# A change to a kernel

A Trainium2 kernel in Tile. Each change is traced through the code before it is run; then its result is given, and at the end why.

## The inputs

From the reference program:

~~~python
D_MODEL = 1024
BATCH = 1
SEQ = 1024
DEPTH = 1
N_M = 4
HD_M = 128
MW = N_M * HD_M
MLSTM_CHUNK = 128
CONV_W = 5
N_A = 4
HD_A = 64
AW = N_A * 2 * HD_A
D_MIX = MW + AW
Q_BLOCK = 128
REL_BUCKETS = 32
REL_MAX_DIST = 128
D_FF = 4 * D_MODEL
EPS = 1e-6
C_QK_M = 0
C_V_M = 2 * MW
C_O_M = 3 * MW
C_G = 4 * MW
C_Q_A = C_G + 4 * N_M
C_K_A = C_Q_A + AW
C_V_A = C_K_A + AW
D_IN = C_V_A + AW
kernel_name = 'hybrid_mlstm_diffattn_block'
_drawn_inputs = setup_inputs
def setup_inputs(seed: int = 0) -> dict:
    key = jax.random.key(seed)
    ks = jax.random.split(key, 20)
    f32 = jnp.float32
    nrm = lambda k, s, sc: jax.random.normal(k, s, f32) * sc
    forget_base = jnp.array([0.0, 1.0, 0.0, 1.0], f32)[:, None] * jnp.linspace(3.0, 6.0, N_M, dtype=f32)[None, :]
    return {
        'x': nrm(ks[0], (BATCH, SEQ, D_MODEL), 1.0),
        'norm1_g': 1.0 + nrm(ks[1], (DEPTH, D_MODEL), 0.02),
        'w_in': nrm(ks[2], (DEPTH, D_MODEL, D_IN), D_MODEL ** -0.5),
        'conv_w': nrm(ks[3], (DEPTH, CONV_W, 2 * MW), CONV_W ** -0.5),
        'conv_b': nrm(ks[4], (DEPTH, 2 * MW), 0.01),
        'gate_b': forget_base[None] + nrm(ks[5], (DEPTH, 4, N_M), 0.1),
        'mlstm_norm_g': 1.0 + nrm(ks[6], (DEPTH, MW), 0.02),
        'q_norm_g': 1.0 + nrm(ks[7], (DEPTH, HD_A), 0.02),
        'k_norm_g': 1.0 + nrm(ks[8], (DEPTH, HD_A), 0.02),
        'lambdas': nrm(ks[9], (DEPTH, 4, HD_A), 0.1),
        'diff_norm_g': 1.0 + nrm(ks[10], (DEPTH, AW), 0.02),
        'rel_bias': nrm(ks[11], (REL_BUCKETS, N_A), 0.5),
        'w_out': nrm(ks[12], (DEPTH, D_MIX, D_MODEL), D_MIX ** -0.5),
        'norm2_g': 1.0 + nrm(ks[13], (DEPTH, D_MODEL), 0.02),
        'w_ff1': nrm(ks[14], (DEPTH, D_MODEL, D_FF), D_MODEL ** -0.5),
        'w_ff2': nrm(ks[15], (DEPTH, D_FF, D_MODEL), D_FF ** -0.5),
    }
def setup_inputs(seed=0):
    import zlib
    import numpy as np
    out = dict(_drawn_inputs(seed))
    spreads = {}
    factors = {'conv_b': 8.0,
     'mlstm_norm_g': 7.942,
     'q_norm_g': 5.437,
     'k_norm_g': 5.831,
     'lambdas': 5.165,
     'diff_norm_g': 5.466,
     'norm2_g': 3.322}
    for name, (base, spread) in spreads.items():
        noise = np.random.default_rng([zlib.crc32(name.encode()), seed]).standard_normal(out[name].shape)
        drawn = base * np.exp(spread * noise) if base else spread * noise
        out[name] = __import__('jax').numpy.asarray(drawn.astype(out[name].dtype))
    for name, factor in factors.items():
        out[name] = (out[name] * factor).astype(out[name].dtype)
    return out
~~~

## The kernel

This version passes the check below. Parts that the changes do not touch are left out, as marked.

~~~python
import heapq
import math
from contextlib import ExitStack, nullcontext
import concourse.bass as bass
import concourse.tile as tile
from concourse import mybir
from concourse._compat import with_exitstack
from concourse.masks import make_identity
F32 = mybir.dt.float32
F32R = mybir.dt.float32r
AF = mybir.ActivationFunctionType
ALU = mybir.AluOpType
# ... lines 13 to 24 left out
N_PAIR = N_FF // 2
# ... lines 26 to 47 left out
        before = [set() for _ in jobs]
        after = [set() for _ in jobs]
# ... lines 50 to 76 left out
        latest, at, t = [None] * n, {}, 4.9
# ... lines 78 to 121 left out
def hybrid_block_kernel(ctx: ExitStack, tc: tile.TileContext, xT, xR, w_v, w_k, w_c, w_va, w_qg, w_o, w_1, w_2, w_2q, vec, rel, outT):
# ... lines 123 to 136 left out
    g_dram = [[tc.dram_tile([2, P, HB], F32, name=f"g_dram{i}_{j}") for j in range(N_PAIR // 2)] for i in range(7)]
# ... lines 138 to 215 left out
    for name, slots, ctx2 in (("wpool2", (0, 1), w2ctx), ("wpool3", (2, 3, 4), wctx)):
# ... lines 217 to 228 left out
    def wstage(name, lo_eng, n=1024):
        hi, lo, raw = w_tiles(name, n)
        def load(src, at, n):
            sl = slice(at, at + n)
            nc.sync.dma_start(raw[:, sl], src[:, sl])
            with issued():
                nc.scalar.activation(hi[:, sl], raw[:, sl], AF.Copy)
            lo_eng.tensor_tensor(lo[:, sl], raw[:, sl], hi[:, sl].bitcast(F32), op=ALU.subtract)
# ... lines 237 to 250 left out
    with tc.tile_pool(reuse_waits="tile", name="ps0", bufs=1, space=PSUM) as ps0:
# ... lines 252 to 255 left out
        H1, H2 = slice(0, HB), slice(HB, S)
# ... lines 257 to 272 left out
        stp.tile([P, 32], F32, name="above")
# ... lines 274 to 300 left out
        def hi(dst, x, reads, writes, g=None, both=True, d=1.0):
# ... lines 302 to 309 left out
            if both:
# ... lines 311 to 320 left out
        def split(dst, x, at, name, g=None, both=True):
            hi(dst, x, [at], [name + "h"], g, both)
# ... lines 323 to 338 left out
        def room(name, slots):
            for i, slot in enumerate(slots):
                def f(i=i, slot=slot):
                    h, l = w_both(slot, f"{name}_{i}")
                    for y in range(2):
                        sl = slice(y * HB, (y + 1) * HB)
                        W[name, 2 * i + y] = h[:, sl], l[:, sl]
# ... lines 346 to 348 left out
        def wsplit2(name, slots, j, x, at, first=False):
# ... lines 350 to 357 left out
        def product(to, a, an, name, slots, start, stop, first=False):
            for j, t in turn:
# ... lines 360 to 363 left out
                def f(j=j, t=t):
                    tt = slice(t * P, (t + 1) * P)
# ... lines 366 to 393 left out
        K0, K1, T1, T2, T3, V1, T4 = (0, 1), (2, 3), (0, 1), (2, 3), (4, 0), (1, 2), (4, 3)
# ... lines 395 to 436 left out
        room("t2", T2)
        for j in range(4):
            split(lambda j=j: A21[j], lambda j=j: hs[j], f"h{j}", f"C{j}")
            wsplit2("t2", T2, j, lambda j=j: kr[j], f"kr{j}")
        for i in range(2):
            add_in([], [f"kr{2 * i}", f"kr{2 * i + 1}"], lambda i=i: kt[i][:, 0:S], lambda i=i: w_k[2 + i], 512, ["n2"])
        product("X", A21, "C", "t2", T2, False, False)
# ... lines 444 to 524 left out
        for i, slot in enumerate((0, 1, 2, 4)):
# ... lines 526 to 608 left out
    def when(t, f, *args):
        heapq.heappush(table, (t + moved.get(len(made), 0.0), len(made), f, args))
        made.append(t)
# ... lines 612 to 616 left out
    def proj(src, name):
# ... lines 618 to 620 left out
        for half in range(2):
            sl = slice(half * HB, (half + 1) * HB)
            for k in range(KT):
                kk = slice(k * P, (k + 1) * P)
                mm3(p[:, sl], whi[:, kk], wlo[:, kk], hhi[k][:, sl], hlo[k][:, sl], k == 0, k == KT - 1)
# ... lines 626 to 704 left out
    def gates():
# ... lines 706 to 708 left out
        it = gp.tile([64, P], F32, name="it")
# ... lines 710 to 732 left out
        dirs = ((slice(0, 32), 1), (slice(32, 64), -1))
        for rows, st in dirs:
            nc.vector.tensor_tensor_scan(b[rows, ::st], ft[rows, ::st], zero[rows, ::st], 0.0, op0=ALU.add, op1=ALU.add)
        nc.vector.tensor_tensor(u, it, b, op=ALU.subtract)
# ... lines 737 to 741 left out
        for (rows, _), at in zip(dirs, (P - 1, 0)):
# ... lines 743 to 783 left out
        for (rows, _), at in zip(dirs, (P - 1, 0)):
# ... lines 785 to 804 left out
    halves = (slice(0, 256), slice(256, N_HALF))
# ... lines 806 to 809 left out
    for t in range(NC):
        if t < NC - 1:
# ... lines 812 to 817 left out
            for n, (k, a, j) in enumerate((k, a, j) for k, a in blocks for j in range(2)):
                tt = slice(a * P, (a + 1) * P)
# ... lines 820 to 855 left out
    O = dict(
# ... lines 857 to 859 left out
        U1=14.66, T0=20.54, T1=20.55, T2=20.56, T3=20.58, T4=20.59, T5=20.6, T6=20.61, T7=20.63, N0=21.75, N1=22.64,
# ... lines 861 to 926 left out
    def mlstm(h, q, k, at):
# ... lines 928 to 959 left out
        def keys(g):
# ... lines 961 to 965 left out
            for i in range(4):
                c = 4 * g + i
                for d in range(2):
                    if c < NC - 1 if d == 0 else c > 0:
                        sl = slice(i * P, (i + 1) * P)
                        act(kt[:, d, sl], pk[:, sl], AF.Copy, scale=wcol[:, idx(d, c) : idx(d, c) + 1])
        def state(c):
# ... lines 973 to 978 left out
            sl = slice(i * P, (i + 1) * P)
            for d in range(d0, d1):
                nc.tensor.matmul(pd[:, d, :], kt[:, d, sl], va[:, c, :], start=True, stop=True)
# ... lines 982 to 999 left out
        def scores(g):
            ps = psM.tile([P, HB], F32, tag="sA", name=f"ps{h}{g}")
            for i in range(4):
                sl = slice((4 * g + i) * P, (4 * g + i + 1) * P)
                nc.tensor.matmul(ps[:, i * P : (i + 1) * P], k[0][:, sl], q[0][:, sl], start=True, stop=True)
# ... lines 1005 to 1011 left out
        def sums(c):
# ... lines 1013 to 1016 left out
            sl = slice(i * P, (i + 1) * P)
            pt = psM.tile([P, 2, 129], F32, tag="tot", name=f"tot{h}{c}")
            for d in range(2):
                inter = (c > 0) if d == 0 else (c < NC - 1)
                nc.tensor.matmul(pt[:, d, :], e[:, d, sl], va[:, c, :], start=True, stop=not inter)
                if inter:
                    nc.tensor.matmul(pt[:, d, :], qs[:, d, sl], st[:, c, d, :], start=False, stop=True)
# ... lines 1024 to 1091 left out
    def rows(tp):
# ... lines 1093 to 1104 left out
        for j, k, some in turn:
            t = 2 * tp + j
            tt = slice(t * P, (t + 1) * P)
# ... lines 1108 to 1120 left out
    def columns(x):
        PJ[x] = p = psA.tile([P, S], F32, tag="pj", name=f"pj_c{x}")
        for half in range(2):
            sl = slice(half * HB, (half + 1) * HB)
            for k in range(KT):
                kk = slice(k * P, (k + 1) * P)
                mm3(p[:, sl], W[x][0][:, kk], W[x][1][:, kk], hhi[k][:, sl], hlo[k][:, sl], k == 0, k == KT - 1)
# ... lines 1128 to 1146 left out
    tpool = bctx.enter_context(tc.tile_pool(reuse_waits="tile", name="tpool", bufs=1, side="right"))
# ... lines 1148 to 1152 left out
    psB = psctx.enter_context(tc.tile_pool(reuse_waits="tile", name="psB", bufs=1, space=PSUM))
    for tag, bufs in (("pl", 2), ("pav", 1), ("pw", 1)):
        psB.tile([P, S if tag == "pl" else HB], F32, tag=tag, name=f"{tag}_first", bufs=bufs)
# ... lines 1156 to 1172 left out
        hd.toe = tpool.tile([P, NTOE], F32, tag="toe", name=f"toe{half}{h}", bufs=2)
        first = h * 2048 + 128 * (4 - 4 * half)
        nc.sync.dma_start(hd.toe, bass.AP(tensor=bt_dram.tensor, offset=bt_dram.offset + first, ap=[[1, P], [1, NTOE]]))
# ... lines 1176 to 1179 left out
    def att_logits(it, m):
        h, qi, qb, hd = it.h, it.qi, it.qb, it.head
        if m == 0:
            it.sm = tpool.tile([P, 32], F32, tag="sm", name=f"sm{qb}{h}", bufs=4)
            it.l = {}
            it.pl = [psB.tile([P, S], F32, tag="pl", name=f"pl{qb}{h}{x}", bufs=2) for x in range(2)]
            for kh in range(2):
                sl = slice(kh * HB, (kh + 1) * HB)
                for n, (i, j) in enumerate(((0, 0), (1, 0), (0, 1))):
                    for x in range(2):
                        r = slice(x * 64, x * 64 + 64)
                        nc.tensor.matmul(
                            it.pl[x][:, sl], hd.q[r, i, qi * P : (qi + 1) * P], hd.kk[r, j, sl], start=n == 0, stop=n == 2
                        )
        it.l[m] = lt = tpool.tile([P, S], F32, tag=f"l{m}", name=f"l{qb}{h}{m}", bufs=3)
# ... lines 1195 to 1199 left out
        lt, sm = it.l[m], it.sm
        nc.scalar.activation(lt, lt, AF.Exp, bias=sm[:, m : m + 1], scale=-1.0, accum_out=sm[:, 2 + m : 3 + m])
    def att_weights(it):
        sm = it.sm
# ... lines 1204 to 1207 left out
        it.a = a = it.l[0]
        nc.vector.scalar_tensor_tensor(a, it.l[1], rc, a, op0=ALU.mult, op1=ALU.add)
        it.pa, it.ats = {}, {}
    def att_across(it, j2):
        it.pa[j2] = pa = psB.tile([P, HB], F32, tag="pa", name=f"pa{it.qb}{it.h}{j2}", bufs=2)
# ... lines 1213 to 1215 left out
        it.ats[j2] = at = tpool.tile([P, HB], F32, tag="at", name=f"at{it.qb}{it.h}{j2}", bufs=4)
# ... lines 1217 to 1219 left out
        it.pav = psB.tile([P, HB], F32, tag=tag, name=f"pav{it.qb}{it.h}")
# ... lines 1221 to 1223 left out
    def att_square(it):
        sm = it.sm
        it.on = tpool.tile([P, P], F32, tag="on", name=f"on{it.qb}{it.h}", bufs=6)
        nc.scalar.activation(it.on, it.pav[:, 0:P], AF.Square, accum_out=sm[:, 5:6])
    def att_root(it):
        sm = it.sm
        nc.gpsimd.tensor_tensor(sm[:, 7:8], sm[:, 5:6], sm[:, 6:7], op=ALU.add)
        rsqrt(sm[:, 7:8], sm[:, 7:8], 1)
    def att_unit(it):
        nc.vector.tensor_scalar(it.on, it.pav[:, 0:P], it.sm[:, 7:8], None, op0=ALU.mult)
    def att_turn(items, V):
        h, half = items[0].h, items[0].half
        po = psB.tile([P, HB], F32, tag="pw" if (half, h) == (0, 2) else "pav", name=f"pt{half}{h}")
        for it in items:
            nc.tensor.transpose(po[:, it.qi * P : (it.qi + 1) * P], it.on, ident)
# ... lines 1239 to 1244 left out
        nc.vector.scalar_tensor_tensor(
            mv[:, 1], V["pr"], dg[:, it.h : it.h + 1], mv[:, 0].bitcast(F32), op0=ALU.mult, op1=ALU.subtract
        )
    def load_mix(half):
        for h in range(NH):
            mix[half][h] = opool.tile([P, 2, HB], F32R, tag=f"mix{h}", name=f"mix{half}{h}")
            nc.gpsimd.dma_start(mix[half][h], mx_dram[h][half])
    r2, acc = {}, {}
    def row_norms(half):
        pc = psF.tile([P, HB], F32, tag="q2", name=f"pr2{half}")
        for t in range(4):
            nc.tensor.matmul(pc[:, t : t + 1], acc[half][:, t * P : (t + 1) * P], ones[:, 0:1], start=True, stop=True)
        rc = mpool2.tile([P, 4], F32, tag="rc", name=f"rc2{half}")
        nc.vector.tensor_scalar(rc, pc[:, 0:4], D * EPS, None, op0=ALU.add)
        rsqrt(rc, rc, 4)
        yield
        p = psF.tile([P, HB], F32, tag="q3", name=f"pb2{half}")
        for t in range(4):
            nc.tensor.matmul(p[:, t * P : (t + 1) * P], rc[:, t : t + 1].to_broadcast([P, P]), ident, start=True, stop=True)
        r2[half] = mpool2.tile([P, HB], F32, tag=("v", "w")[half], name=f"r2{half}")
        nc.vector.tensor_copy(r2[half], p)
    order = ExitStack()
    order.enter_context(tc.manual_schedule(engines={E.PE, E.DVE, E.Activation, E.Pool, E.SP}))
    A = dict(
        G0=-0.05, G1=0.219, E0=0.984, E1=1.396, W=1.626, A0=2.667, A1=2.819, C0=2.714, C1=2.824, P=3.534, SQ=3.666,
        RS=3.676, ON=3.783, TU=4.131, TH=4.141, TL=4.177, LD=-2.901, LV=-1.095, PF=-4, PS=1.015, PE=0.388, PT=1.671,
        PB=1.957, PW=-3.566, PH=-2.613, PL=-1.973, PX=-0.258, SW=15.195, OF=18.423, OS=0.979, OE=0.323, OQ=0.587,
        OA=1.385, OW=-3.888, OH=-2.551, OL=-2.267, HF=34.3, HS=0.375, LM=33, HE=0.3, HQ=0.415, HA=0.425, HW=-1.4,
        HH=-0.861, HL=-0.4, HX=-3.083, S2=35.3, N0=36.2, N1=36.9, XN=37.278, XD=0.78, XH=1.108, XL=1.118, WN=37.523,
        WD=0.8, WL=0.227, RE=35.494,
    )
    clock[0] = -99.0
    def split_ahead(tiles, src, lo_eng, t, pre, floor=-99.0):
        T = {}
        def room():
            T[0] = tiles()
            nc.sync.dma_start(T[0][2][:, 0:1024], src)
        def hi():
            act(T[0][0][:, 0:1024], T[0][2][:, 0:1024], AF.Copy)
        def lo():
            h, l, raw = T[0]
            lo_eng.tensor_tensor(l[:, 0:1024], raw[:, 0:1024], h[:, 0:1024].bitcast(F32), op=ALU.subtract)
        floor = max(floor, A["SW"] + 0.01 if pre in "OH" else -99.0)
        when(max(t + A[pre + "W"], floor), room)
        when(max(t + A[pre + "H"], floor), hi)
        when(max(t + A[pre + "L"], floor), lo)
        return T
    def gate_pieces():
        w_at = [A["PF"] + 4 * h * A["PS"] for h in range(NH)]
        for h in range(NH):
            T = gate_w[h] if h < 2 else split_ahead(lambda h=h: w_tiles(f"o{h}"), w_c[8 + h], nc.gpsimd, w_at[h], "P")
            for g in range(2):
                gate_unit(h, g, T, w_at[h] + 2 * g * A["PS"])
    def gate_unit(h, g, T, t):
        sl = slice(g * HB, (g + 1) * HB)
        V = {}
        def part(k0):
            if k0 == 0:
                tag, bufs = ("pa", 2) if (h, g) == (0, 1) else ("pw", 1)
                V["p"] = psB.tile([P, HB], F32, tag=tag, name=f"po{h}{g}", bufs=bufs)
            for k in range(k0, k0 + 4):
                kt = slice(k * P, (k + 1) * P)
                mm3(V["p"], T[0][0][:, kt], T[0][1][:, kt], hhi[k][:, sl], hlo[k][:, sl], k == 0, k == KT - 1)
        def room():
            V["mf"] = spool.tile([P, HB], F32, tag="mf", name=f"mfo{h}{g}")
            nc.sync.dma_start(V["mf"], mf_dram[h][g])
        def out():
            V["so"] = spool.tile([P, HB], F32, tag="so", name=f"so{h}{g}")
            nc.vector.tensor_tensor(V["so"], V["p"], rb[:, sl], op=ALU.mult)
            nc.scalar.activation(V["so"], V["so"], AF.Tanh, scale=0.5)
        def gate():
            nc.vector.scalar_tensor_tensor(V["so"], V["so"], 1.0, V["mf"], op0=ALU.add, op1=ALU.mult)
        def both():
            mm = spool.tile([P, 2, HB], F32R, tag="mm", name=f"mm{h}{g}")
            nc.scalar.activation(mm[:, 0], V["so"], AF.Copy)
            nc.gpsimd.tensor_tensor(mm[:, 1], V["so"], mm[:, 0].bitcast(F32), op=ALU.subtract)
            nc.gpsimd.dma_start(mx_dram[h][g], mm.bitcast(F32))
        s = A["PS"]
        when(t + A["PX"], room)
        when(t, part, 0)
        when(t + s, part, 4)
        when(t + s + A["PE"], out)
        when(t + s + A["PT"], gate)
        when(t + s + A["PB"], both)
    def swap():
        nonlocal ypool, yq, y, cctx, opool
        spctx.close()
        w2ctx.close()
        actx.close()
        ypool = ctx.enter_context(tc.tile_pool(reuse_waits="tile", name="ypool", bufs=1))
        yq = [[ypool.tile([P, 2, HB], F32, tag=f"y0_{j}", name=f"y0_{j}") for j in range(KT // 2)]]
        y = [[yq[0][n // 2][:, n % 2] for n in range(KT)]]
        cctx = ExitStack()
        opool = cctx.enter_context(tc.tile_pool(reuse_waits="tile", name="opool", bufs=1))
        mix[1][NH:] = [opool.tile([P, 2, HB], F32R, name=f"mix1{NH + h}") for h in range(NH)]
        load_mix(0)
    ypool = yq = y = cctx = opool = None
    def w_out(n, half=0):
        raw = opool.tile([P, 1024], F32, tag="raw", name=f"raw_wo{half}{n}", bufs=2)
        hi = opool.tile([P, 1024], F32R, tag="woh", name=f"hi_wo{half}{n}", bufs=3)
        return hi, opool.tile([P, 1024], F32R, tag="wol", name=f"lo_wo{half}{n}", bufs=3), raw
    def first_half():
        sl = slice(0, HB)
        for n in range(KT):
            t = A["OF"] + 2 * n * A["OS"]
            T = split_ahead(lambda n=n: w_out(n), w_o[n], nc.gpsimd, t, "O")
            out_tile(n, T, t, sl)
    def out_tile(n, T, t, sl):
        V = {}
        def part(k0):
            if k0 == 0:
                V["p"] = psB.tile([P, HB], F32, tag="pw", name=f"pw0{n}")
                nc.sync.dma_start(y[0][n], xT[n][:, sl])
            for k in range(k0, k0 + 4):
                kt = slice(k * P, (k + 1) * P)
                mm3(V["p"], T[0][0][:, kt], T[0][1][:, kt], mix[0][k][:, 0], mix[0][k][:, 1], k == 0, k == KT - 1)
        def add():
            if n == 0:
                acc[0] = opool.tile([P, HB], F32, tag="yacc", name="yacc0")
            nc.vector.tensor_tensor(y[0][n], V["p"], y[0][n], op=ALU.add)
        def square():
            V["sq"] = acc[0] if n == 0 else opool.tile([P, HB], F32, tag="ysq", name=f"ysq0{n}", bufs=1)
            nc.scalar.activation(V["sq"], y[0][n], AF.Square)
            nc.scalar.dma_start(y_dram[0][n], y[0][n])
        def sum_up():
            if n > 0:
                nc.vector.tensor_tensor(acc[0], acc[0], V["sq"], op=ALU.add)
        when(t, part, 0)
        when(t + A["OS"], part, 4)
        when(t + A["OS"] + A["OE"], add)
        when(t + A["OS"] + A["OQ"], square)
        when(t + A["OS"] + A["OA"], sum_up)
    def item_pieces(n, it):
        def on(name, f, *args):
            when(n + A[name], f, it, *args)
        if n % 4 == 0:
            when(n + A["LD"] if n else -98.0, att_load, it)
            when(n + A["LV"] if n else -97.0, att_load_v, it)
        for m in range(2):
            on(f"G{m}", att_logits, m)
            on(f"E{m}", att_exp, m)
            on(f"A{m}", att_across, m)
            on(f"C{m}", att_copy, m)
        on("W", att_weights)
        on("P", att_product)
        on("SQ", att_square)
        on("RS", att_root)
        on("ON", att_unit)
        if n % 4 == 3:
            V = {}
            when(n + A["TU"], att_turn, items[n - 3 : n + 1], V)
            when(n + A["TH"], att_hi, it, V)
            when(n + A["TL"], att_lo, it, V)
    def push(x):
        heapq.heappush(table, x)
    def at_times(slots, transfers):
        for (f, *args), t in zip(transfers, slots):
            push((t, 10**6 + 200 + len(table), f, args))
    spread(1.2, 1.6, coarse_sums("c7"), push)
    spread(15.5, 1.2, coarse_sums("a7"), push)
    spread(21.7, 1.4, coarse_sums("c6")[:6], push)
    pace = cst[:, 25:26]
    def add_with(n, f, *args):
        nc.gpsimd.tensor_copy(pace, y[1][n][:, 0:1])
        f(*args)
    gate_pieces()
    when(A["SW"], swap)
    first_half()
    for n, it in enumerate(items):
        item_pieces(n, it)
    def h_part(V, n, first, end):
        if first == 0:
            V[0] = psum1(n)
        k_order = (4, 5, 6, 0, 1, 2, 3, 7)
        hi, lo, _ = V["w"][0]
        for j in range(first, end):
            k = k_order[j]
            kt = slice(k * P, (k + 1) * P)
            mm3(V[0], hi[:, kt], lo[:, kt], mix[1][k][:, 0], mix[1][k][:, 1], j == 0, j == KT - 1)
    def h_room(n):
        nc.sync.dma_start(y[1][n], xT[n][:, HB:])
    def h_add(V, n):
        nc.vector.tensor_tensor(y[1][n], V[0], y[1][n], op=ALU.add)
    def h_square(V, n):
        if n == 0:
            acc[1] = opool.tile([P, HB], F32, tag="yacc1", name="yacc1")
        V["sq"] = acc[1] if n == 0 else opool.tile([P, HB], F32, tag="ysq", name=f"ysq1{n}", bufs=1)
        nc.scalar.activation(V["sq"], y[1][n], AF.Square)
        nc.scalar.dma_start(y_dram[1][n], y[1][n])
    def h_sum(V, n):
        if n > 0:
            nc.vector.tensor_tensor(acc[1], acc[1], V["sq"], op=ALU.add)
    def psum1(n):
        if n < 2:
            return psB.tile([P, HB], F32, tag=("pw", "pa")[n], name=f"pw1{n}", bufs=n + 1)
        return psF.tile([P, HB], F32, tag=f"q{4 + n % 4}", name=f"pw1{n}")
    when(A["LM"], load_mix, 1)
    u = A["HS"]
    parts_at = {0: ((0, 0, 7), (3.5, 7, 8)), 1: ((1.75, 0, 4), (2.75, 4, 7), (3.75, 7, 8))}
    ends = {0: 3.75, 1: 4.0}
    for n in range(2, KT):
        parts_at[n] = ((2 * n, 0, 4), (2 * n + 1, 4, 8))
        ends[n] = 2 * n + 2.0
    def room_at(n):
        return A["HF"] + u * ends[n - 3] + 0.01 if n > 2 else -99.0
    for n in range(KT):
        t = A["HF"] + u * parts_at[n][0][0]
        V = {"w": split_ahead(lambda n=n: w_out(n, 1), w_o[n], nc.vector, t, "H", room_at(n))}
        for p, first, end in parts_at[n]:
            when(A["HF"] + u * p, h_part, V, n, first, end)
        t = A["HF"] + u * ends[n]
        when(max(t + A["HX"], A["S2"] + 0.02), h_room, n)
        when(t + A["HE"], h_add, V, n)
        if 1 <= n < 7:
            f, *args = coarse_sums("a6")[n - 1]
            push((t + A["HE"] + 0.005, 10**6 + 200 + len(table), add_with, (n, f, *args)))
        when(t + A["HQ"], h_square, V, n)
        when(t + A["HA"], h_sum, V, n)
    def run(until):
        while table and table[0][0] < until:
            _, _, f, args = heapq.heappop(table)
            f(*args)
    run(A["S2"])
    tpool.tile([P, 88], F32, name="above")
    bctx.close()
    mctx2, fctx = ExitStack(), ExitStack()
    mpool2 = mctx2.enter_context(tc.tile_pool(reuse_waits="tile", name="mpool2", bufs=1, side="right"))
    y1pool = mctx2.enter_context(tc.tile_pool(reuse_waits="tile", name="y1pool", bufs=1, side="right"))
    xctx = ExitStack()
    xpool = xctx.enter_context(tc.tile_pool(reuse_waits="tile", name="xpool", bufs=1, side="right"))
    yq.append([y1pool.tile([P, 2, HB], F32, tag=f"y1_{j}", name=f"y1_{j}") for j in range(KT // 2)])
# ... lines 1476 to 1478 left out
    def cut_hi(dst, src, idx=slice(None)):
        nc.scalar.activation(dst[0][idx], src, AF.Copy)
    def cut_lo(dst, src, idx=slice(None)):
# ... lines 1482 to 1506 left out
    def x_part(i, src, j):
        return xf[i], src[j], (slice(None), slice(2 * j, 2 * j + 2))
# ... lines 1509 to 1536 left out
    def when(t, f, *args):
        table.append((t + moved.get(len(table), 0.0), len(table), f, args))
    bank = {}
    def product(p, wf, wi, i, start, stop):
        for k in range(4):
            kt = slice(k * P, (k + 1) * P)
# ... lines 1543 to 1554 left out
    at = lambda i: (slice(None), i)
    ops = {
# ... lines 1557 to 1562 left out
        4: lambda c: product(bank[c, 3], wd[c % 2], at(slice(None)), 4, False, True),
# ... lines 1564 to 1579 left out
    begin[N_PAIR] = T2 = t
    t1, tv, tw, sq1, sq2, gs1, gs2 = {}, {}, {}, {}, {}, {}, {}
    sub, add = ALU.subtract, ALU.add
    def mlp_tile(tag, c, bufs=1):
        return mpool2.tile([P, HB], F32, tag=tag, name=f"{tag}_{c}", bufs=bufs)
    def store(i, c, src, eng=nc.sync):
        eng.dma_start(g_dram[i - 1][c // 2][c % 2], src)
# ... lines 1587 to 1605 left out
    def again_s11(c):
        new_sq1(c)
        nc.sync.dma_start(sq1[c][:, 0], g_dram[0][c // 2][c % 2])
# ... lines 1609 to 1726 left out
        when(hi, lambda: cut_hi(*x_part(i, src, j)))
        when(lo, lambda: cut_lo(*x_part(i, src, j)))
    for j in range(2):
        d = 0.45 * j
        when(5.6 + d, diff, b11, b11, b12, sub, j)
        when_x(5.1 + d, 6.5 + d, 3, b22, j)
        when(7.4 + d, diff, b12, b22, b12, sub, j)
        when(8.3 + d, diff, b22, b22, b11, add, j)
        when_x(8.9 + d, 9.2 + d, 6, b22, j)
        when_x(6.9 + d, 10.95 + d, 5, b11, j)
        when_x(9.9 + d, 12.9 + d, 7, b12, j)
        when(14.02 + 2 * d, diff, b21, b22, b21, sub, j)
        when_x(14.3 + 2 * d, 14.5 + 2 * d, 4, b21, j)
    when_cut(8.2, 10.05, "d", 0)
    when(10.1, sum_s, 0)
    when(10.2, sum_7, 0)
    when(10.3, sum_u, 0)
    when_cut(10.5, 10.9, "u", 0)
    when_cut(10.95, 11.8, "e", 0)
    when(12.3, sum_3, 0)
    when_cut(12.4, 12.7, "3", 0)
    when(12.2, load_o, 1)
    when(12.5, load_o, 2)
    when(13.2, load_e, 2, True)
    NJ = N_PAIR // 2
    P_ORDER = (1, 2, 7, 5, 6, 4, 3)
    U2 = 1.035
    steps = []
    for two, one in ((1, 6), (2, 7), (4, 5)):
        fine = [[(two, p, q) for q in range(2)] for p in P_ORDER]
        coarse = [(one, 0, j) for j in range(NJ)]
        if one == 6:
            steps += [coarse.pop(0)]
        for g in fine:
            steps += g + coarse[:1]
            coarse = coarse[1:]
        steps += coarse
    steps += [(3, 0, j) for j in range(NJ)]
    step_at, t = [], T2
    for i, p, _ in steps:
        step_at.append(t)
        t += U2 if p else 2
    step_at.append(t)
    nth, rank = {}, []
    for i, p, _ in steps:
        rank.append(nth.setdefault(p > 0, 0))
        nth[p > 0] += 1
    place = {x: s for s, x in enumerate(steps)}
    end_of = {i: step_at[max(s for s, x in enumerate(steps) if x[0] == i) + 1] for i in range(1, 8)}
    zpools = {}
    wide, zbx = {}, {}
    def open_za():
        xctx.close()
        zpools["a"] = mctx2.enter_context(tc.tile_pool(reuse_waits="tile", name="zapool", bufs=1, side="right"))
        wide[1] = [zpools["a"].tile([P, 4, 2, HB], F32, tag=f"A{q}", name=f"wide1{q}") for q in range(2)]
    def open_z():
        fctx.close()
        zpools["z"] = ctx.enter_context(tc.tile_pool(reuse_waits="tile", name="zpool", bufs=1))
        zp["w"].append(parts(zpools["z"], "zw", [P, 2, HB]))
        zp["g"].append(parts(zpools["z"], "zg", [P, 2, HB]))
    def add_row(x):
        table.append(x)
    copier[0] = nc.sync
    def pairs(first, each, what):
        for n, (copy, more) in enumerate(zip(*what)):
            for x, d in ((copy, -2.6), (more, 0)):
                table.append((first + each * n + d, 10**6 + len(table), x[0], x[1:]))
    pairs(44.2, 4.2, [coarse_sums(f"{x}6")[6:] + coarse_sums(f"{x}5") + coarse_sums(f"{x}3")[:4] for x in "ca"])
    pairs(T2 + 40.2, 6.0, [coarse_sums(f"{x}3")[4:] for x in "ca"])
    when(ends_at[2, N_PAIR - 1], open_za)
    when(T2, open_z)
    zp = {"w": list(wa), "g": [we, wb]}
    def zparts(x, s):
        return zp[x][s % 3]
    def z_tile(name, tag, bufs=1, pool="z"):
        return zpools[pool].tile([P, 2, HB], F32, tag=tag, name=name, bufs=bufs)
    def four(x):
        return x.rearrange("p a b -> p (a b)").rearrange("p (j n) -> p j n", n=256)
    def open_wide(i):
        pool, tag = ("z", "B") if i == 2 else ("a", "A")
        wide[i] = [zpools[pool].tile([P, 4, 2, HB], F32, tag=f"{tag}{q}", name=f"wide{i}{q}") for q in range(2)]
    def load_wide(i, j):
        nc.sync.dma_start(wide[i][j // 4][:, j % 4], g_dram[i - 1][j].rearrange("c p t -> p c t"))
    def quarter(i, q, b, th):
        return wide[i][q][:, :, b, th * 256 : (th + 1) * 256]
    operand = {1: (0, 0), 2: (1, 0), 5: (0, 0), 6: (0, 0), 7: (0, 1), 3: (1, 1), 4: (0, 0)}
    def wide_sum(i, p, q):
        b11, b12, b21, b22 = (quarter(i, q, *x) for x in ((0, 0), (0, 1), (1, 0), (1, 1)))
        out, x, y, op = {5: (b11, b11, b12, sub), 6: (b11, b22, b11, add), 7: (b12, b22, b12, sub), 4: (b11, b11, b21, sub)}[p]
        nc.vector.tensor_tensor(out, x, y, op=op)
    zraw, graw = {}, {}
    held = {}
    def load_w(s):
        i, p, x = steps[s]
        if p == 1 and i != 2 or s == 0:
            t = mpool2.tile([P, 2, HB], F32, tag="re" if s == 0 or x == 0 else "ro", name=f"zw{s}", bufs=2 if s == 0 or x == 0 else 1)
        elif p == 1:
            t = z_tile(f"zw{s}", "rc", 2)
        else:
            t = z_tile(f"zw{s}", "zt", 4)
        if p == 1:
            held[i, x] = t
        zraw[s] = t
        if p:
            src = w2_fine(i, *{1: (0, 0), 2: (0, 1), 4: (1, 1), 5: (1, 1)}[p])[x]
        else:
            src = {6: s6, 7: s7, 5: s5, 3: s3}[i][x]
        nc.sync.dma_start(t.rearrange("p a b -> p (a b)"), src)
    def more_w(s):
        i, p, q = steps[s]
        if p != 5:
            zraw[s] = held[i, q]
        more = w2_fine(i, *{7: (1, 0), 6: (1, 1), 3: (0, 1), 5: (1, 0)}[p])[q]
        nc.gpsimd.dma_start(zraw[s].rearrange("p a b -> p (a b)"), more, accum_op=add)
    def fetch(s):
        i, _, j = steps[s]
        graw[s] = ypool.tile([P, 2, HB], F32, tag=f"y0_{(rank[s] + 1) % 4}", name=f"g{i}_{j}")
        nc.sync.dma_start(graw[s], g_dram[i - 1][j].rearrange("c p t -> p c t"))
    def cut_w(s, f):
        f(zparts("w", s), zraw[s])
    def cut_g(s, f):
        i, p, q = steps[s]
        if p:
            f([four(x) for x in zparts("g", s)], quarter(i, q, *operand[p]))
        else:
            f(zparts("g", s), graw[s])
    banks = {}
    def bank_of(x, name):
        banks[x] = psF.tile([P, HB], F32, tag=f"q{x}", name=name)
    def coarse_step(s):
        i, _, j = steps[s]
        fresh = i != 3
        if fresh and j == 0:
            for n in range(4):
                bank_of(n, f"z{i}_{n}")
        loop = [(b, n) for b in range(2) for n in range(4)]
        if j == NJ - 1:
            loop = [(b, n) for n in range(4) for b in range(2)]
        for b, n in loop:
            p = banks[n]
            nn = slice(n * P, (n + 1) * P)
            wh, wl = (t[:, b, nn] for t in zparts("w", s))
            gh, gl = (t[:, b] for t in zparts("g", s))
            go = fresh and j == 0 and b == 0
            end = j == NJ - 1 and b == 1
            nc.tensor.matmul(p, wh, gh, start=go, stop=False, skip_group_check=True)
            nc.tensor.matmul(p, wh, gl, start=False, stop=False, skip_group_check=True)
            nc.tensor.matmul(p, wl, gh, start=False, stop=end, skip_group_check=True)
    sub_bank = {1: 4, 2: 4, 6: 5, 5: 6, 3: 6, 7: 7, 4: 7}
    def fine_step(s):
        i, p, q = steps[s]
        x = sub_bank[p]
        fresh = p in (1, 6, 5, 7) and q == 0
        if fresh:
            bank_of(x, f"z{i}{p}")
        wh, wl = (four(t) for t in zparts("w", s))
        gh, gl = (four(t) for t in zparts("g", s))
        for j in range(4):
            for n in range(2):
                o = banks[x][:, n * 256 : (n + 1) * 256]
                nn = slice(n * P, (n + 1) * P)
                go, end = fresh and j == 0 and n == 0, q == 1 and j == 3 and n == 1
                nc.tensor.matmul(o, wh[:, j, nn], gh[:, j], start=go, stop=False, skip_group_check=True)
                nc.tensor.matmul(o, wh[:, j, nn], gl[:, j], start=False, stop=False, skip_group_check=True)
                nc.tensor.matmul(o, wl[:, j, nn], gh[:, j], start=False, stop=end, skip_group_check=True)
    zx, zv, r00, r01, r10, r11 = ({} for _ in range(6))
# ... lines 1893 to 1909 left out
    def part(d, rr, th):
        return d[rr][:, :, th * 256 : (th + 1) * 256]
# ... lines 1912 to 1925 left out
        b = two_by(banks[sub_bank[p]])
        if p in (2, 7):
            pair_tile(zx, "zx", 0, p // 5)
        if p == 2:
            nc.scalar.activation(part(zx, 0, 0), b, AF.Copy)
        elif p == 7:
            tt(part(zx, 1, 1), two_by(fw[1]), b, op=sub)
        elif p == 3:
            tt(part(zx, 0, 1), b, two_by(fv[1]), op=sub)
        else:
            tt(part(zx, 1, 0), two_by(fv[1]), b, op=sub)
    def more_parts(i, d, p, one):
        plus, minus = (add, sub) if one else (sub, add)
        rr, th = {2: (0, 0), 7: (1, 1), 3: (0, 1), 4: (1, 0)}[p]
        o, b = part(d, rr, th), two_by(banks[sub_bank[p]])
        tt(o, o, b, op=plus if p in (2, 3) else minus)
    def early_parts(i, d, p, one):
        plus, minus = (add, sub) if one else (sub, add)
        rr, th, x, op = {7: (1, 1, fw, plus), 3: (0, 1, fv, minus), 4: (1, 0, fv, plus)}[p]
        o = part(d, rr, th)
        tt(o, o, two_by(x[i]), op=op)
    def finish(i, n):
        k, y = n // 2, n % 2
        if i == 6:
            if y == 0:
                pair_tile(zv, "zv", 2, k)
            tt(zv[k][:, y], banks[n], zx[k][:, y], op=sub)
        elif i == 7:
            tt(zx[k][:, y], zv[k][:, y], banks[n], op=sub)
        elif i == 5:
            tt(zx[k][:, y], zx[k][:, y], banks[n], op=sub)
        else:
            for q, eng in enumerate((nc.scalar, nc.sync) if n == 3 else (nc.sync,)):
                sl = slice(q * 256, (q + 1) * 256) if n == 3 else slice(0, HB)
                o = r01[k][:, y, sl]
                tt(o, o, banks[n][:, sl], op=add)
                eng.dma_start(outT[n][:, HB + sl.start : HB + sl.stop], o)
    def fresh_zv(k):
        pair_tile(zv, "zc", 2, k)
        spare(zv, zx, 1.0, k)
    for s, (i, p, x) in enumerate(steps):
        t, e = step_at[s], step_at[s + 1]
        b = step_at[s - 2] if s >= 2 else T2 - 1.65 + 0.8 * s
        gap = (t - b) / 4
        if s < 2:
            gap = 0.3
        when(t, fine_step if p else coarse_step, s)
        if p in (5, 6, 7, 4) and p:
            first = place[i, 7 if p == 5 else p, 0]
            when(step_at[first - 4] + (0.3, 1.2)[x] if p == 5 else step_at[first - 3] + (0.2, 0.9)[x], wide_sum, i, p, x)
        when(b + 0.02, cut_g, s, cut_hi)
        when(b + 0.05 + gap, cut_g, s, cut_lo)
        when(b + 0.03 + gap, cut_w, s, cut_hi)
        when(b + 0.06 + 2 * gap, cut_w, s, cut_lo)
        if p in (7, 6, 3) and p:
            when(step_at[place[i, {7: 1, 6: 7, 3: 6}[p], x] - 1] + 0.6, more_w, s)
        else:
            when((T2 - 7, T2 - 5.8, T2 - 5.7)[s] if s < 3 else max(t - (9 if p == 5 else 6.5), T2 + 0.01 * s), load_w, s)
        if p == 5:
            when(t - 7.5, more_w, s)
        if not p:
            when(max(t - 7.5, T2 - 3.95 + 0.4 * t - 0.4 * T2), fetch, s)
        if p and x == 1:
            if p == 1:
                when(e + 0.01, keep_x, i)
            if p == 6:
                when(e + 0.01, make_fv, i)
                when(e + 0.02, make_fw, i)
            if p in (2, 6, 3, 4):
                g = 7 if p == 6 else p
                if i == 1:
                    when(e + 0.04, first_parts, g)
                else:
                    d, one = (r00, True) if i == 2 else (zv, False)
                    when(e + 0.04, more_parts, i, d, g, one)
                    if p != 2:
                        when(step_at[place[i, 6, 1] + 1] + {7: 0.03, 4: 0.9, 3: 1.3}[g], early_parts, i, d, g, one)
        if not p and x == NJ - 1:
            for n in range(4):
                f = t + 0.5 * (n + 1) + (-0.01 if i == 5 else 0.01)
                when(max(f, end_of[1] + 0.02 + 0.01 * n) if i == 6 else f, finish, i, n)
    end = end_of
    for j in range(NJ):
        when(T2 - 3.9 if j < 7 else T2 - 2.9, load_wide, 1, j)
        when(T2 + 5 + 2.7 * j, load_wide, 2, j)
        when(end[1] + 3.1 + 2.2 * j, load_wide, 4, j)
    when(T2 + 4.9, open_wide, 2)
    when(end[1] + 3, open_wide, 4)
    d0 = end[5]
    for k in range(2):
        when(T2 + 20, room, r00, "ra", k)
        when(T2 + 20, room, r01, "rb", k)
        when(end[1] + 0.3 + 0.5 * k, spare, r00, zx, 1.0, k)
        when(end[1] + 1.5 + k, spare, r01, zv, -1.0, k)
        when(end[7] + 0.6 + 0.6 * k, fresh_zv, k)
        for m, (d, name, row, half) in enumerate(((r00, "ea", 0, 0), (r01, "eb", 0, 1), (zv, "ec", 1, 0), (zx, "ed", 1, 1))):
            t = d0 + 1.2 + 1.6 * (2 * m + k)
            when(max(t - 4, d0 - 3 + 0.1 * k), residual, d, name, row, half, k)
            when(t, add_rest, d, row, half, k)
            if m != 1:
                when(t + 0.6, out_pair, d, row, half, k)
    for _, _, f, args in sorted(table, key=lambda x: x[:2]):
        f(*args)
    mpool2.tile([P, 80], F32, name="above2")
    mctx2.close()
def _buckets():
    first = [1, 2, 3, 4, 5, 6, 7, 8, 12, 16, 23, 32, 46, 64, 91]
    def bucket(d):
        return sum(abs(d) >= f for f in first) + (16 if d > 0 else 0)
    runs = []
    for i in range(2047):
        b = bucket(i - 1023)
        if runs and runs[-1][0] == b:
            runs[-1][2] = i + 1
        else:
            runs.append([b, i, i + 1])
    return runs
def kernel(x, norm1_g, w_in, conv_w, conv_b, gate_b, mlstm_norm_g, q_norm_g, k_norm_g, lambdas,
           diff_norm_g, rel_bias, w_out, norm2_g, w_ff1, w_ff2):
    import numpy as np
    import concourse.bacc as bacc
    from concourse.bass_utils import run_bass_kernel_spmd
    w = np.asarray(w_in)[0]
    def ctile(m):
        n = m.shape[1] // P
        return np.ascontiguousarray(m.reshape(-1, P, n, P).transpose(2, 1, 0, 3)).reshape(n, P, -1)
    def block(m):
        return np.ascontiguousarray(m.reshape(4, 2, P, 512).transpose(0, 2, 1, 3)).reshape(4, P, 1024)
    gates = w[:, 2048:2064].reshape(1024, 2, 2, 4).transpose(0, 2, 1, 3).reshape(1024, 16)
    qg = np.concatenate([w[:, 2064:2576], gates], axis=1)
    qg = np.ascontiguousarray(qg.reshape(4, 2, P, N_HALF).transpose(0, 2, 1, 3))
    cols = np.concatenate([w[:, 0:1024], w[:, 1536:2048]], axis=1)
    w2 = np.asarray(w_ff2)[0].reshape(8, 2, 2, P, 2, 512)
    fine = w2.reshape(2, 4, 2, 2, P, 2, 2, 256)
    w2q = np.stack([fine[:, :, :, col, :, row].transpose(4, 2, 0, 3, 1, 5) for row, col in ((0, 0), (0, 1), (1, 1))])
    w2q = np.ascontiguousarray(w2q).reshape(3, 4, 2, P, 1024)
    w2 = np.ascontiguousarray(w2.transpose(4, 2, 0, 3, 1, 5)).reshape(4, 8, P, 1024)
    vec = np.zeros((P, V_N), np.float32)
    per = lambda a: np.asarray(a)[0].reshape(-1, P).T
    vec[:, V_G1 : V_G1 + 8] = per(norm1_g)
    vec[:, V_CW : V_CW + 40] = np.asarray(conv_w)[0].reshape(5, 8, P).transpose(2, 1, 0).reshape(P, 40)
    vec[:, V_CB : V_CB + 8] = per(conv_b)
    vec[:, V_MG : V_MG + 4] = per(mlstm_norm_g)
    vec[:, V_DG : V_DG + 4] = per(diff_norm_g)
    vec[:, V_G2 : V_G2 + 8] = per(norm2_g)
    vec[:, V_QG] = np.tile(np.asarray(q_norm_g)[0], 2)
    vec[:, V_KG] = np.tile(np.asarray(k_norm_g)[0], 2)
    gb = np.asarray(gate_b)[0].reshape(2, 2, 4)
    vec[0:64, V_GI] = np.repeat(gb[:, 0, :].reshape(8), 8)
    vec[0:64, V_GF] = np.repeat(gb[:, 1, :].reshape(8), 8)
    vec[:, V_LM : V_LM + 256] = np.asarray(lambdas)[0].reshape(1, 256)
    ins = {
        "xT": np.ascontiguousarray(np.asarray(x)[0].T).reshape(KT, P, S),
        "xR": np.ascontiguousarray(np.asarray(x)[0]).reshape(NC, P, D),
        "w_v": block(w[:, 1024:1536]),
        "w_k": block(w[:, 2576:3088]),
        "w_c": ctile(cols),
        "w_va": block(w[:, 3088:3600]),
        "w_qg": qg.reshape(4, P, 1056),
        "w_o": ctile(np.asarray(w_out)[0]),
        "w_1": ctile(np.asarray(w_ff1)[0]),
        "w_2": w2,
        "w_2q": w2q,
        "vec": vec,
        "rel": np.ascontiguousarray(rel_bias),
    }
    nc = bacc.Bacc("TRN2", target_bir_lowering=False, num_devices=1, dynamic_dma_scratch_size=8192)
    arrays, args = {}, []
    for name, a in ins.items():
        arrays[f"in_{name}_dram"] = a
        args.append(nc.dram_tensor(f"in_{name}_dram", a.shape, mybir.dt.from_np(a.dtype), kind="ExternalInput").ap())
# ... lines 2097 to 2102 left out
~~~

## The check

Each version is built for the chip and then run in the instruction-level simulator with its race detector on. The run must end, and the outputs must be finite and agree with the reference within bounds. A version can fail by a data race, a semaphore race, a deadlock, NaN or inf, wrong values, a read of memory that it has not written, or a refusal by the build. The simulator fills memory that was never written with NaN and refuses most reads of bytes that still belong to an earlier tile. Tile gives a tile its slot at its first write; tiles of one tag take their slots in the order in which the code first writes them, while other ready work may be reordered; a deadlock over slots is found when the kernel is built.

## Change 1, to the kernel above

~~~diff
--- before.py
+++ after.py
@@ -1325,7 +1325,7 @@
         when(t + s, part, 4)
         when(t + s + A["PE"], out)
         when(t + s + A["PT"], gate)
-        when(t + s + A["PB"], both)
+        when(t + s + A["PB"] + (0.25 if (h, g) == (3, 1) else 0), both)
     def swap():
         nonlocal ypool, yq, y, cctx, opool
         spctx.close()
@@ -1389,7 +1389,7 @@
         on("P", att_product)
         on("SQ", att_square)
         on("RS", att_root)
-        on("ON", att_unit)
+        when(n + A["ON"] + (0.2 if 9 <= n <= 14 else 0), att_unit, it)
         if n % 4 == 3:
             V = {}
             when(n + A["TU"], att_turn, items[n - 3 : n + 1], V)
~~~

### Trace

1. Hunk one: in `gate_unit`, the time of `both` for (h, g) = (3, 1) grows by 0.25. It touches tags "mm" and "so" in `spool`, and DRAM `mx_dram[3][1]`. Hunk two: in `item_pieces`, `att_unit` for n = 9..14 moves from n + 3.783 to n + 3.983. It touches `it.on` (tag "on", bufs=6), `it.pav` (PSUM, tag "pav" or another in a left-out line) and `it.sm` column 7 (tag "sm", bufs=4).

2. Times of `both`. With PF=-4 and PS=1.015, `w_at[3]` = -4 + 12·1.015 = 8.18. For g=1, t = 8.18 + 2.03 = 10.21. Then `part` runs at 10.21 and 11.225, `out` at 11.613, `gate` at 12.896, and `both` at 10.21+1.015+1.957 = 13.182, now 13.432.

3. Does `both` still precede `swap`, which closes pools? SW = 15.195, and 13.432 is earlier. `load_mix(0)` reads `mx_dram[h][0]` inside `swap`; `load_mix(1)` at LM = 33 reads `mx_dram[3][1]`. Both stay after the writer in trace order, so Tile still sees write then read.

4. Does another user of "so" or "mm" fall between 13.182 and 13.432? (3,1) is the last gate unit, so no later `room`, `out` or `both` claims "so", "mf" or "mm". The heap's sequence number is unchanged: each `when` is still called once in the same order, so `made` and `moved` keep their indices. That closes hunk one.

5. Hunk two, same-item order. For n = 9: RS 12.676, old ON 12.783, new ON 12.983. The consumer is `att_turn`, called at the last item of the group, n % 4 == 3, at n + 4.131, reading `it.on` of four items. Group 8..11: turn at 15.131, while items 9, 10, 11 write units at 12.983, 13.983, 14.983. Group 12..15: turn at 19.131; 13 and 14 have units at 16.983 and 17.983, and 15 keeps 18.783. All units precede their turn.

6. The question of `it.pav`: the next item's `att_product` allocates pav at n+1+3.534 = n + 4.534. The new unit is at n + 3.983, before it. `att_square` of the next item at n + 4.666 is also later. With "pav" bufs=1, the read at n + 3.983 is thus traced before the next first write.

7. `att_turn` shares "pav": `po` uses tag "pav" at group end unless (half, h) = (0, 2). For group 8..11 the turn is at 15.131; item 11's unit at 14.983 precedes it by 0.148, and item 12's product is at 15.534. The group 12..15 turn at 19.131 comes after item 15's unit, and item 14's unit at 17.983 precedes item 15's product at 18.534. No pav tile is read after its slot's next claim. The tag selection line in `att_product` is left out, but this bound holds for adjacent items on one slot.

8. `it.sm`, bufs=4: the slot of item n is claimed by item n+4 at `att_logits`, G0 = -0.05, so n + 3.95. The old unit at n + 3.783 came before; the new unit at n + 3.983 comes after. Item 9: unit at 12.983; item 13's `att_logits(0)` at 12.95 calls `tpool.tile(..., tag="sm")`. Does that matter? The slot is given at the first write, not at the `tile()` call. `att_logits` at m=0 writes pl with matmuls and `lt` in part; lines 1195–1199 are left out. The first write to sm visible is `att_exp` with `accum_out=sm[:, 2 + m : 3 + m]`, at n + 4 + 0.984. However `bias=sm[:, m : m + 1]` is read there, so column m must be written earlier, and the only candidates are lines 1195–1199, which straddle `att_logits` and `att_exp`.

9. Which function holds that write? `att_exp` opens within 1195–1199, since the visible `lt, sm = it.l[m], it.sm` is its first body line. Therefore the remaining four lines belong to `att_logits` apart from the `def`. Since `bias` needs column m written and the two visible `att_exp` lines write only 2 + m, the write falls in `att_logits`, at 12.95 in trace order, ahead of item 9's unit at 12.983.

10. Consequence: item 13's sm write needs item 9's slot to be released, which depends on item 9's unit on the vector engine. The schedule is `manual_schedule` with E.DVE in it, so the vector order is the written order. The row statistic is likely a vector operation over the logits; then it sits ahead of `att_unit` on the same queue while waiting for that unit to release sm. That is a cycle: the write waits for the read behind it. Items 10, 11, 12, 13, 14 repeat it with 14, 15 and so on, where item n+4 exists (items run to 31 given `when` up to 34).

11. Tag "on": bufs=6, claimed at SQ, n + 6 + 3.666, later than the turn at worst n + 7.131 for the group's first item, unchanged here.

12. Weighing: hunk one closes on `both` before `swap`. Hunk two inverts the last read of sm[n] against the first write of sm[n+4]; under manual order that is expected to be a slot wait that cannot be met, reported at build.

Verdict before the run: it deadlocks (chance of passing: 7 in 100).

### Result

The version deadlocked.

~~~text
DeadlockException: Deadlock detected!
Tile sm23_4435 (needed by I-4451, InstCustomDveAnt from kernel.py::1196) is waiting for a slot of tag 'sm' of pool 'tpool' (bufs=4); all of that tag's slots are held by sm03_4317, sm13_4380, sm22_4166, sm32_4238.
Tile pl330_4492 (needed by I-4494, InstMatmult from kernel.py::1191) is waiting for a slot of tag 'pl' of pool 'psB' (bufs=2); all of that tag's slots are held by pl230_4436, pl231_4437.
Tile toe11_4665 (needed by I-4666, InstDMACopy from kernel.py::1175) is waiting for a slot of tag 'toe' of pool 'tpool' (bufs=2); all of that tag's slots are held by toe03_4109, toe10_4378.
If the tiles on a line above must be live at the same time, raise bufs= for their tag or give some of them another tag.
  line 2098, in kernel: with tile.TileContext(nc) as tc:
~~~

## Trying a fix

Step 10 found this: `sm23` at line 1196 waits for its fourth predecessor `sm22`, whose late `att_unit` stands behind that vector write. The `pl` and `toe` lines follow from it. `sm13` got its slot, so item 9 escaped, likely through `moved`. The unit must come before n + 3.95.

~~~diff
--- before.py
+++ after.py
@@ -1390,5 +1390,5 @@
         on("SQ", att_square)
         on("RS", att_root)
-        when(n + A["ON"] + (0.2 if 9 <= n <= 14 else 0), att_unit, it)
+        when(n + A["ON"] + (0.06 if 9 <= n <= 14 else 0), att_unit, it)
         if n % 4 == 3:
             V = {}
~~~

The unit now falls at n + 3.843, still later than before the change and past the next item's `att_copy` at n + 3.824, but 0.107 ahead of `att_logits` of item n + 4. The last read of `sm` again precedes the first write that needs its slot. No tile grows. The risk is `moved`, whose entries are left out and may shift either call by more than that margin; the first fault may also have hidden another. Chance of passing: 84 in 100.

The patched version passed the check.

The run confirms that an earlier `att_unit` ends the deadlock; the patched version was not run on a chip. It cures the fault without extra order, giving up 0.14 of the 0.2 delay. "The unit must come before n + 3.95" holds only for four slots, since the message itself offers raising `bufs=`, and only for nominal times, which the left-out `moved` may shift. Item 9's escape through `moved` stays a guess about left-out lines. Hunk one passed only in combination.

## Why change 1 failed

Under `manual_schedule` each listed engine keeps the written order, so a tile's last read has to stand ahead of the same engine's first write to the tile that needs its slot. The rule is inferred from the name `manual_schedule` with its `engines=` list and from the build's message. Before the change, A["ON"] = 3.783 against 4 + G0 = 3.95 left a nominal margin of 0.167, which a delay of 0.2 exceeds.

On a chip. The build stops while the instructions are being ordered, so no program exists and nothing reaches a chip.

The trace in hindsight. Steps 8 to 10 decided it: n + 3.95 against n + 3.983, with the vector engine held in written order. Step 9 guessed at left-out lines and step 10 at the engine; `InstCustomDveAnt` at line 1196 bears both out.

Step 10 names item 13 against item 9 first, but the build stopped at item 14. Why item 13's `sm` got its slot is open; the left-out `moved` may shift times.

Step 10's count, "items run to 31", fits four heads of eight query blocks (`SEQ` over `Q_BLOCK`), but its ground, "given `when` up to 34", is weak: LM = 33 and HF = 34.3 are times and prove no count.

Step 7 leaves the tag line of `att_product` unseen. It also treats the turn of group 8..11 as a claim of "pav", but that group is (half, h) = (0, 2), whose `po` takes "pw"; its conclusion about `pav` is not harmed.

To carry over. When a piece is delayed under a manual schedule, compare the new place of its last use of a tile with the first write of the tile that needs that slot, here `bufs` tiles of the tag later. On one engine the use must stand first; on two engines, check that the use waits for nothing that is queued behind that write.
